# A change to a kernel

A Trainium2 kernel in Tile. Each change is traced through the code before it is run; then its result is given, and at the end why.

## The inputs

From the reference program:

~~~python
D_MODEL = 1024
BATCH = 1
SEQ = 1024
DEPTH = 1
DEC_BATCH = 8
DEC_SEQ = 4
PAST_LEN = 512
PAGE_SIZE = 128
MIX_WIDTH = D_MODEL
ATTN_WIDTH = MIX_WIDTH // 2
SSM_WIDTH = MIX_WIDTH - ATTN_WIDTH
HEAD_DIM = 64
N_HEADS = ATTN_WIDTH // HEAD_DIM
SSM_GROUP = 16
N_GROUPS = SSM_WIDTH // SSM_GROUP
STATE_DIM = 64
D_FF = 4 * D_MODEL
PLE_DIM = 256
Q_BLOCK = 128
IN_WIDTH = 3 * ATTN_WIDTH + N_HEADS + SSM_WIDTH
ALPHA = (2.0 * DEPTH) ** 0.25
BETA = (8.0 * DEPTH) ** -0.25
LN_EPS = 1e-5
FGATE_BIAS = 3.0
DT_MIN = 1e-3
DT_MAX = 1e-1
NEG_INF = -1e30
kernel_name = "fox_s5_parallel_heads_deepnorm_step"
~~~

The reference program's inputs, by name, type and shape:

~~~text
x_prompt: float32 [1, 1024, 1024]
x_sample: float32 [8, 4, 1024]
cache_k: float32 [1, 40, 128, 8, 64]
cache_v: float32 [1, 40, 128, 8, 64]
cache_logf: float32 [1, 40, 128, 8]
state_re: float32 [1, 8, 32, 64]
state_im: float32 [1, 8, 32, 64]
page_table: int32 [8, 4]
p_prompt: float32 [1, 1, 1024, 256]
p_sample: float32 [1, 8, 4, 256]
ln_in_g: float32 [1024]
ln_in_b: float32 [1024]
w_in: float32 [1, 1024, 2056]
b_f: float32 [1, 8]
lam_re: float32 [1, 32, 64]
lam_im: float32 [1, 32, 64]
log_dt: float32 [1, 32]
b_re: float32 [1, 32, 64, 16]
b_im: float32 [1, 32, 64, 16]
c_re: float32 [1, 32, 16, 64]
c_im: float32 [1, 32, 16, 64]
d_skip: float32 [1, 32, 16]
w_glu: float32 [1, 512, 512]
b_glu: float32 [1, 512]
w_out: float32 [1, 1024, 1024]
ln1_g: float32 [1, 1024]
ln1_b: float32 [1, 1024]
w_up: float32 [1, 1024, 4096]
w_down: float32 [1, 4096, 1024]
w_pe: float32 [1, 256, 1024]
w_pg: float32 [1, 1024, 1024]
b_pg: float32 [1, 1024]
ln2_g: float32 [1, 1024]
ln2_b: float32 [1, 1024]
~~~

## The kernel

This version passes the check below. Parts that the changes do not touch are left out, as marked.

~~~python
from contextlib import ExitStack
import numpy as np
import concourse.bass as bass
import concourse.tile as tile
from concourse import mybir
F32 = mybir.dt.float32
F32R = mybir.dt.float32r
I32 = mybir.dt.int32
U32 = mybir.dt.uint32
AF = mybir.ActivationFunctionType
ALU = mybir.AluOpType
AX = mybir.AxisListType
PSUM = bass.MemoryType.PSUM
DRAM = bass.MemoryType.DRAM
D = 1024
T = 1024
NS = 32
NT = T + NS
KD = D // 128
CH = NT // 3
HN = NT // 2
PC = NT // 4
H = 8
HD = 64
AW = 512
L = 8
NC = T // L
CB = NC + 8
NG = 32
GH = 16
FF = 4096
ALPHA = float(2.0 ** 0.25)
EPS = 1e-5
NEG = -1e30
TWO_PI = 6.283185307179586
MAGIC = 12582912.0
# ... lines 37 to 60 left out
def fox_s5_step(tc, a, o):
    nc = tc.nc
    V, S, G, PE, SY = nc.vector, nc.scalar, nc.gpsimd, nc.tensor, nc.sync
    ctx = ExitStack()
    def pool(name, bufs=1, stack=ctx, side="left", space=None):
        if space is DRAM:
            return stack.enter_context(tc.tile_pool(name=name, bufs=bufs, space=space))
        kw = {} if space is None else {"space": space}
        return stack.enter_context(tc.tile_pool(name=name, bufs=bufs, side=side, reuse_waits="tile", **kw))
    def tt(e, out, x, y, op):
        e.tensor_tensor(out, x, y, op=op)
    def ts(e, out, x, s1, op0, s2=None, op1=None):
        if op1 is None:
            e.tensor_scalar(out, x, s1, None, op0=op0)
        else:
            e.tensor_scalar(out, x, s1, s2, op0=op0, op1=op1)
    def stt(out, x, s, y, op0, op1):
        V.scalar_tensor_tensor(out=out, in0=x, scalar=s, in1=y, op0=op0, op1=op1)
    def f(x):
        return x.bitcast(F32)
    MUL, ADD, SUB, MAX, MIN = ALU.mult, ALU.add, ALU.subtract, ALU.max, ALU.min
# ... lines 82 to 85 left out
    def psum(name, **bufs):
        if cur:
            cur["ctx"].close()
        cur["ctx"] = ExitStack()
        cur["pool"] = pool(name, stack=cur["ctx"], space=PSUM)
        cur["bufs"] = bufs
    def bank2(name, tag="w"):
        return cur["pool"].tile([128, 2, 512], F32, tag=tag, name=name, bufs=cur["bufs"][tag])
    def bank(name="x", tag="b"):
        return cur["pool"].tile([128, 512], F32, tag=tag, name=name, bufs=cur["bufs"][tag])
    psum("psA", w=2, b=2, f=2)
    cst = cp.tile([128, OM], F32, name="cst")
    ident = cst[:, IDENT:IDENT + 128]
    hd = dp.tile([NT, D], F32, name="hd")
    qd = dp.tile([2, AW, NT], F32, name="qd")
    kkd = dp.tile([2, AW, NT], F32, name="kkd")
    vd = dp.tile([NT, AW], F32, name="vd")
    mixd = dp.tile([D, NT], F32, name="mixd")
    ud = dp.tile([4, 128, L * CB], F32, name="ud")
    yd = dp.tile([4, 128, L * CB], F32, name="yd")
    kd = dp.tile([NG, GH, 128], F32, name="kd")
    rld = dp.tile([H, T], F32, name="rld")
    mxd = dp.tile([H, 2, 8, 128], F32, name="mxd")
    cad = dp.tile([H, 10, T], F32, name="cad")
    pfd = dp.tile([8, H, 512], F32, name="pfd")
    lfd = dp.tile([8, H, 4], F32, name="lfd")
    w_in = a["w_in"][0]
    tiles = [(i * 128, 128) for i in range(8)] + [(T, NS)]
    mh = cp.tile([128, 1], F32, name="mh")
    V.memset(mh, -0.5)
    def tok_rows(prompt, sample, t0, r):
        return prompt[t0:t0 + r] if t0 < T else sample
    x_p, x_s = a["x_prompt"][0], a["x_sample"].rearrange("b t d -> (b t) d")
    def col128(vec, n, name, p=cp):
        t = p.tile([128, n], F32, name=name)
        SY.dma_start(out=t, in_=vec.rearrange("(k p) -> p k", p=128))
        return t
    def bcast(vec, name, p):
        t = p.tile([128, D], F32, name=name)
        SY.dma_start(out=t, in_=vec.rearrange("(o d) -> o d", o=1).broadcast_to([128, D]))
        return t
    def load_w(ap, nk=8, hi_eng=None):
        raw = wp.tile([128, nk, 128], F32, tag="raw", name="raw", bufs=2)
        SY.dma_start(out=raw, in_=ap.rearrange("(k p) c -> p k c", p=128))
        hi = wp.tile([128, nk, 128], F32R, tag="whi", name="whi", bufs=2)
        lo = wp.tile([128, nk, 128], F32R, tag="wlo", name="wlo", bufs=2)
        S.copy(hi, raw)
        tt(V, lo, raw, f(hi), SUB)
        return hi, lo
    def mm3(outs, w, x, nk):
        whi, wlo = w
        xhi, xlo = x
        for out, c0, n in outs:
            for k in range(nk):
                for i, (wt, xt) in enumerate(((whi, xhi), (whi, xlo), (wlo, xhi))):
                    PE.matmul(out, lhsT=wt[:, k], rhs=xt[:, k, c0:c0 + n],
                              start=(k == 0 and i == 0), stop=(k == nk - 1 and i == 2))
    def dense(w, x, nk, n=CH, last=CH):
        p2, p1 = bank2("mm2"), bank("mm1")
        mm3([(p2[:, 0, :n], 0, n), (p2[:, 1, :n], n, n), (p1[:, :last], 2 * n, last)], w, x, nk)
        return p2[:, :, :n], p1[:, :last]
    def ln_norm(p, halves, r):
        st = p.tile([128, 2, 6], F32, tag="lnst", name="st", bufs=3)
        for j, x in enumerate(halves):
            V.bn_stats(out=st[:r, j, :], in_=x)
        mv = p.tile([128, 2], F32, tag="lnmv", name="mv", bufs=3)
        V.bn_aggr(out=mv[:r], in_=st[:r])
        rs = p.tile([128, 1], F32, tag="lnrs", name="rs", bufs=3)
        ts(V, rs[:r], mv[:r, 1:2], EPS, ADD)
        tt(G, rs[:r], rs[:r], mh[:r], ALU.pow)
        nb = p.tile([128, 1], F32, tag="lnnb", name="nb", bufs=3)
        stt(nb[:r], mv[:r, 0:1], -1.0, rs[:r], MUL, MUL)
        return nb, rs
    hctx = ExitStack()
    hp = pool("hT", stack=hctx)
    hhi = hp.tile([128, KD, NT], F32R, name="hhi")
    hlo = hp.tile([128, KD, NT], F32R, name="hlo")
    with ExitStack() as st0:
        lp = pool("ln0", stack=st0, side="right")
        def load_x(i):
            t0, r = tiles[i]
            xt = lp.tile([128, D], F32, tag="x", name="xt", bufs=3)
            SY.dma_start(out=xt[:r], in_=tok_rows(x_p, x_s, t0, r))
            return xt
        xts = [load_x(0)]
        SY.dma_start(out=ident, in_=a["consts"][:, IDENT:IDENT + 128])
        g_b = bcast(a["ln_in_g"], "lng", lp)
        b_b = bcast(a["ln_in_b"], "lnb", lp)
        wvh = lp.tile([128, KD, AW], F32R, name="wvh")
        wvl = lp.tile([128, KD, AW], F32R, name="wvl")
        for k in range(0, KD, 2):
            raw = wp.tile([128, 2, AW], F32, tag="raw", name="rawv", bufs=2)
# ... lines 178 to 182 left out
        for i, (t0, r) in enumerate(tiles):
            xt = xts[i] if i < 3 else load_x(i)
            nb, rs = ln_norm(lp, [xt[:r, :512], xt[:r, 512:]], r)
            ht = lp.tile([128, D], F32, tag="h", name="ht", bufs=2)
# ... lines 187 to 200 left out
            vs = lp.tile([128, AW], F32, tag="v", name="vs", bufs=2)
# ... lines 202 to 204 left out
    SY.dma_start(out=cst[:, TRI:OM], in_=a["consts"][:, TRI:OM])
# ... lines 206 to 213 left out
    with ExitStack() as st1:
        sc = pool("ssmc", stack=st1)
        sp = pool("ssm", 1, stack=st1, side="right")
        NP2 = 2 * HD
        def bc(x, shape, *axes):
            for ax in axes:
                x = x.unsqueeze(ax)
            return x.broadcast_to(shape)
        def small(name):
            return sc.tile([128, NG], F32, name=name)
        def flip(name="xps"):
            return bank(name, "f")
        lamt = sc.tile([64, 2, 64], F32, name="lamt")
# ... lines 227 to 231 left out
        lam = sc.tile([128, 2, NG], F32, name="lam")
# ... lines 233 to 235 left out
        SY.dma_start(out=ldt, in_=a["log_dt"].broadcast_to([128, NG]))
        def exp_acc(x, name):
            n, r, q = small(name + "n"), small(name + "r"), small(name + "q")
            ni = sc.tile([128, NG], I32, name=name + "i")
# ... lines 240 to 258 left out
        def wrap(x, name):
            n, r = small(name + "n"), small(name + "r")
            ts(V, n, x, 1.0 / TWO_PI, MUL, MAGIC, ADD)
            ts(V, n, n, MAGIC, SUB)
            stt(r, n, -C1, x, MUL, ADD)
            stt(r, n, -C2, r, MUL, ADD)
            stt(r, n, -C3, r, MUL, ADD)
            ts(V, r, r, 3.1415925, MIN, -3.1415925, MAX)
            return r
        hpi = sc.tile([128, 1], F32, name="hpi")
        V.memset(hpi, float(np.pi / 2))
        dt = exp_acc(ldt, "dt")
        th, mg = small("th"), small("mg")
# ... lines 272 to 276 left out
        S.activation(out=sn, in_=thr, func=AF.Sin)
        S.activation(out=cs, in_=thr, func=AF.Abs)
        S.activation(out=cs, in_=cs, func=AF.Sin, scale=-1.0, bias=hpi)
        pr = sc.tile([128, 9, NG], F32, name="pr")
        pi = sc.tile([128, 9, NG], F32, name="pi")
# ... lines 282 to 285 left out
        ta = sc.tile([128, 4, NG], F32, name="ta")
# ... lines 287 to 296 left out
        den, nr, cr_, ci_, tb = small("den"), small("nr"), small("cfr"), small("cfi"), small("tb")
# ... lines 298 to 311 left out
        bbr, bbi = (sc.tile(sh, F32, name=n) for n in ("bbr", "bbi"))
        bri = ep.tile([128, 2, NG, GH], F32, tag="e", name="bri")
        bre, bim = bri[:, 0], bri[:, 1]
        tc1 = ep.tile(sh, F32, tag="kt", name="tc1", bufs=1)
# ... lines 316 to 324 left out
        p1, p2 = (sc.tile([128, 9, NG], F32, name=n) for n in ("p1", "p2"))
        q1, q2 = (sc.tile([128, L, NG], F32, name=n) for n in ("q1", "q2"))
# ... lines 327 to 336 left out
        crr, cii = (sc.tile([128, NG, GH], F32, name=n) for n in ("crr", "cii"))
        for dst, nm in ((crr, "c_re"), (cii, "c_im")):
            ct = ep.tile([128, 4, 2, HD], F32, tag="e", name="ct")
# ... lines 340 to 345 left out
        h0 = sc.tile([128, 8, NG], F32, name="h0")
        h0w = sc.tile([128, 8, NG], F32, name="h0w")
        for dst, order in ((h0, ("state_re", "state_im")), (h0w, ("state_im", "state_re"))):
            t = ep.tile([128, 2, 2, HD], F32, tag="e", name="h0t")
# ... lines 350 to 355 left out
        fs = sc.tile([128, 8, NG], F32, name="fs")
        a4 = sc.tile([128, 2, NG], F32, name="a4")
# ... lines 358 to 364 left out
        hlast = sc.tile([128, NG], F32, name="hlast")
# ... lines 366 to 372 left out
        fr, fh, fl_ = (sc.tile([128, 16], F32, name=n) for n in ("fr", "fh_", "fl_"))
        fhr = sc.tile([128, 16], F32R, name="fhr")
        m8p = sc.tile([128, 16], F32, name="m8p")
# ... lines 376 to 384 left out
        def tables(m):
            tcos = sp.tile(sh, F32, tag="tcos", name="tcos")
            tsin = sp.tile(sh, F32, tag="tsin", name="tsin")
            q = slice(4 * m, 4 * m + 4)
            t1, t2 = (sp.tile(sh, F32, tag=n, name=n) for n in ("ra", "rb"))
            tt(V, t1, bc(fh[:, q], sh, 2), bc(iota, sh, 1), MUL)
            tt(V, t2, bc(fl_[:, q], sh, 2), bc(iota, sh, 1), MUL)
            n = sp.tile(sh, F32, tag="rc", name="rn")
# ... lines 393 to 402 left out
        dsk = sc.tile([128, 8], F32, name="dsk")
# ... lines 404 to 407 left out
        def operators(m):
            gs = slice(8 * m, 8 * m + 8)
            def outer(x, y, n):
                xb = x[:, gs].unsqueeze(2).broadcast_to([128, 8, n, GH])
                yb = y[:, :, gs].rearrange("p j g -> p g j").unsqueeze(3).broadcast_to([128, 8, n, GH])
                return xb, yb
            pt_ = sp.tile([128, 8, 9, GH], F32, tag="pts", name="pts", bufs=2)
            tmp = sp.tile([128, 8, 9, GH], F32, tag="cat", name="cat", bufs=1)
# ... lines 416 to 419 left out
            ab = sp.tile([128, 8, L, GH], F32, tag="ab", name="ab", bufs=1)
            abt = sp.tile([128, 8, L, GH], F32, tag="cat", name="abt", bufs=1)
# ... lines 422 to 424 left out
            q_ = sp.tile([128, 8, 128], F32, tag="qt", name="qt", bufs=2)
# ... lines 426 to 431 left out
            bs = sp.tile([128, 8, 32], F32, tag="bs", name="bs")
# ... lines 433 to 442 left out
            ks = sp.tile([128, 2, 128], F32, tag="ks", name="ks", bufs=1)
# ... lines 444 to 449 left out
            tp = sp.tile([128, 8, 128], F32, tag="toep", name="toep", bufs=2)
# ... lines 451 to 455 left out
        def chunks(w):
            for c in range(3):
                ps = bank("mmc", ptag[0])[:, :CH]
                mm3([(ps, c * CH, CH)], w, (hhi, hlo), KD)
                yield c, ps
        u_t = {}
        def project_u(m):
            w = load_w(w_in[:, 3 * AW + H + 128 * m:3 * AW + H + 128 * (m + 1)])
            us = sp.tile([128, L, CB], F32, tag="us", name="us", bufs=1)
# ... lines 465 to 473 left out
            ut = sp.tile([128, 8, CB], F32, tag="ut", name="ut", bufs=2)
# ... lines 475 to 478 left out
        def mixer(m):
            ut, q_, pt_, tp = u_t.pop(m), qt.pop(m), pts.pop(m), toep.pop(m)
            q4 = slice(4 * m, 4 * m + 4)
            xs = sp.tile([128, 4, 2, CB], F32, tag="xs", name="xs")
# ... lines 483 to 494 left out
            xa, xb, ra, rb = (sp.tile(sh, F32, tag=n, name=n) for n in ("xa", "xb", "ra", "rb"))
# ... lines 496 to 501 left out
            rm = sp.tile(sh, F32, tag="rc", name="rm")
# ... lines 503 to 509 left out
            hs = sp.tile([128, 4, 2, NC + 1], F32, tag="hs", name="hs")
            G.memset(hs[:, :, :, 0:1], 0.0)
            ha, hb = (sp.tile(sh, F32, tag=n, name=n) for n in ("ra", "rb"))
            ra, rb = (sp.tile(sh, F32, tag=n, name=n) for n in ("rc", "rd"))
# ... lines 514 to 525 left out
            yg = sp.tile([128, 8, CB], F32, tag="us", name="yg")
# ... lines 527 to 546 left out
        if True:
            rawf = sp.tile([128, KD, H], F32, tag="ra", name="rawf")
            SY.dma_start(out=rawf, in_=w_in[:, 3 * AW:3 * AW + H].rearrange("(k p) c -> p k c", p=128))
            wf = sp.tile([128, KD, 40], F32R, tag="xs", name="wf")
# ... lines 551 to 553 left out
            bf = sc.tile([8, 1], F32, name="bf")
            SY.dma_start(out=bf, in_=a["b_f"].rearrange("o h -> h o"))
            fx = ep.tile([8, 3, CH], F32, tag="e", name="fx")
# ... lines 557 to 568 left out
            A, B, C, Dd = (sp.tile([128, 72], F32, tag=t, name=n) for n, t in
# ... lines 570 to 585 left out
            lf = ep.tile([8, NT], F32, tag="e", name="lf")
# ... lines 587 to 597 left out
            one = sp.tile([8, T], F32, tag="qt", name="one", bufs=2)
            G.memset(one, 1.0)
            c_ = ep.tile([8, T], F32, tag="e", name="csum")
            V.tensor_tensor_scan(out=c_, data0=one, data1=lf[:, 0:T], initial=0.0, op0=MUL, op1=ADD)
            cx = ep.tile([128, T], F32R, tag="e", name="cx")
# ... lines 603 to 609 left out
        ks_t = cp.tile([128, 4, NS], F32, name="kst")
        qs_t = cp.tile([128, 4, NS], F32, name="qst")
        def project_k(m):
            w = load_w(w_in[:, AW + 128 * m:AW + 128 * (m + 1)])
            ke = ep.tile([128, NT], F32, tag="e", name="ke")
            for c, ps in chunks(w):
                cs_ = slice(c * CH, (c + 1) * CH)
                kh = ep.tile([128, CH], F32R, tag="eh", name="kh")
                kl = ep.tile([128, CH], F32R, tag="el", name="kl")
# ... lines 619 to 625 left out
            for u in range(3):
                kt = ep.tile([128, 4, 128], F32, tag="kt", name="kt", bufs=1)
# ... lines 628 to 638 left out
        def project_q(m):
            w = load_w(w_in[:, 128 * m:128 * (m + 1)])
            for c, ps in chunks(w):
                cs_ = slice(c * CH, (c + 1) * CH)
                qh = ep.tile([128, CH], F32R, tag="eh", name="qh")
                ql = ep.tile([128, CH], F32R, tag="el", name="ql")
                S.mul(qh, ps, -0.125)
                stt(ql, ps, -0.125, f(qh), MUL, SUB)
                SY.dma_start(out=qd[0, 128 * m:128 * m + 128, cs_], in_=f(qh))
                SY.dma_start(out=qd[1, 128 * m:128 * m + 128, cs_], in_=f(ql))
            tt(G, qs_t[:, m], f(qh[:, CH - NS:CH]), f(ql[:, CH - NS:CH]), ADD)
# ... lines 650 to 660 left out
        so = sc.tile([128, 3, 128], F32, name="so")
# ... lines 662 to 676 left out
    msk = ap_.tile([128, 512], F32, name="msk", bufs=1)
    G.memset(msk[:, 0:384], 0.0)
    G.tensor_copy(msk[:, 384:512], cst[:, TRI:TRI + 128])
    lsum = ap_.tile([128, H, 12], F32, name="lsum", bufs=1)
    def maxima(h):
        hs_ = slice(h * 64, h * 64 + 64)
        qa = aq_.tile([128, T], F32R, tag="qa", name="qa", bufs=3)
        qb = aq_.tile([128, T], F32R, tag="qb", name="qb", bufs=3)
        ka = aq_.tile([128, T], F32R, tag="ka", name="ka", bufs=3)
        kb = aq_.tile([128, T], F32R, tag="kb", name="kb", bufs=3)
# ... lines 687 to 689 left out
        SY.dma_start(out=f(qb[0:64]), in_=qd[1, hs_, 0:T])
        SY.dma_start(out=f(kb[0:64]), in_=kkd[0, hs_, 0:T])
        SY.dma_start(out=f(qb[64:68]), in_=cad[h, 0:4])
        SY.dma_start(out=f(kb[64:70]), in_=cad[h, 4:10])
        at[h] = (qa, qb, ka, kb)
        nm = ap_.tile([128, 8], F32, tag="nm", name="nm")
        for i in range(8):
            W = 128 * (i + 1)
# ... lines 698 to 700 left out
            if nb == 2:
                nm1 = ap_.tile([128, 1], F32, tag="nm1", name="nm1")
# ... lines 703 to 719 left out
        mx = ap_.tile([8, 2, 128], F32R, tag="mx", name="mx")
        S.mul(mx[:, 0], t, -1.0)
        stt(mx[:, 1], t, -1.0, f(mx[:, 0]), MUL, SUB)
        SY.dma_start(out=mxd[h].rearrange("a i c -> i a c"), in_=f(mx))
        SY.dma_start(out=f(qb[68:70]), in_=mxd[h].rearrange("a i c -> a (i c)"))
        yield
    def values(h):
        hs_ = slice(h * 64, h * 64 + 64)
        qa, qb, ka, kb = at.pop(h)
        vr = aq_.tile([128, 8, HD], F32, tag="vr", name="vr")
        SY.dma_start(out=vr, in_=vd[0:T].rearrange("(i p) c -> p i c", p=128)[:, :, hs_])
        vv = aq_.tile([128, 8, 2, HD], F32R, tag="vv", name="vv")
# ... lines 732 to 734 left out
        for j in range(8):
            q0 = 128 * j
            ps_ = {}
            for u, (lo, hi) in enumerate(((q0, 512), (max(q0, 512), T))):
# ... lines 739 to 746 left out
                pe = ap_.tile([128, 512], F32, tag="pe", name="pe", bufs=4)[:, 0:n]
                S.activation(out=pe, in_=ps, func=AF.Exp, scale=-1.0)
                ph = ap_.tile([128, 512], F32R, tag="ph", name="ph", bufs=4)[:, 0:n]
                V.tensor_copy(ph, pe)
                pl = ap_.tile([128, 512], F32R, tag="pl", name="pl", bufs=4)[:, 0:n]
                tt(G, pl, pe, f(ph), SUB)
                ps_[u] = (ph, pl)
            for u, (lo, hi) in enumerate(((q0, 512), (max(q0, 512), T))):
# ... lines 755 to 761 left out
                if j == last:
                    ol = ap_.tile([64, 512], F32, tag="ol", name="ol", bufs=1)
                    S.copy(ol, po[u][64:128])
                    oh = ap_.tile([64, 512], F32, tag="oh", name="oh")
# ... lines 766 to 768 left out
    at = {}
    ahead = (x for h in range(H) for x in maxima(h))
    def steps(n):
        for _ in range(n):
            next(ahead, None)
# ... lines 774 to 780 left out
    rl = ap_.tile([128, H, 8], F32, name="rl", bufs=1)
# ... lines 782 to 785 left out
    rlt = ap_.tile([64, 128], F32, name="rlt", bufs=1)
    S.copy(rlt, t)
    SY.dma_start(out=rld.rearrange("h (i c) -> (h i) c", c=128), in_=rlt)
    hctx.close()
    with ExitStack() as st1:
        bp = pool("smp", 2, stack=st1)
        om_c = bp.tile([128, 512], F32, name="om_c", bufs=1)
        SY.dma_start(out=om_c, in_=a["consts"][:, OM:END])
        pt32 = a["page_table"].rearrange("b p -> (b p)").bitcast(I32).rearrange("(n w) -> n w", w=2)[:, 0:1]
        idx = bp.tile([32, 1], I32, name="idx", bufs=1)
        SY.dma_start(out=idx, in_=pt32)
        idr = bp.tile([1, 32], I32, name="idr", bufs=1)
        SY.dma_start(out=idr, in_=pt32.rearrange("n w -> w n"))
        pf = bp.tile([32, 128, H], F32, name="pf", bufs=1)
        G.indirect_dma_start(out=pf.rearrange("n t h -> n (t h)"), out_offset=None,
                             in_=a["cache_logf"][0].rearrange("n t h -> n (t h)"),
                             in_offset=bass.IndirectOffsetOnAxis(ap=idx.bitcast(U32), axis=0))
        pfh = bp.tile([32, H, 128], F32, name="pfh", bufs=1)
# ... lines 804 to 806 left out
        c_ = bp.tile([64, 516], F32, name="c_", bufs=1)
        SY.dma_start(out=c_[:, 0:512], in_=pfd.rearrange("b h t -> (b h) t"))
        SY.dma_start(out=c_[:, 512:516], in_=lfd.rearrange("b h t -> (b h) t"))
        on = bp.tile([64, 516], F32, name="on", bufs=1)
        G.memset(on, 1.0)
        cc = bp.tile([64, 516], F32, name="cc", bufs=1)
        V.tensor_tensor_scan(out=cc, data0=on, data1=c_, initial=0.0, op0=MUL, op1=ADD)
        nc_ = bp.tile([64, 516], F32, name="nc_", bufs=1)
        ts(V, nc_, cc, -1.0, MUL)
        qbd = bp.tile([128, 8, 4, 32], F32, name="qbd", bufs=1)
# ... lines 817 to 820 left out
        vsm = bp.tile([NS, AW], F32, name="vsm", bufs=1)
        SY.dma_start(out=vsm, in_=vd[T:NT])
        oT = bp.tile([128, 4, NS], F32, name="oT", bufs=1)
        for half in range(2):
            sel = cst[0:64, SEL + half * 128:SEL + half * 128 + 128]
            kTs = []
            for b4 in range(4):
                b = half * 4 + b4
                kT = bp.tile([128, 4, 4, 128], F32, tag="kT", name="kT", bufs=4)
                for g in range(4):
                    kp = bp.tile([128, AW], F32, tag="kp", name="kp", bufs=3)
# ... lines 832 to 859 left out
            cq = bp.tile([128, 4], F32, tag="cq", name="cq")
            tt(V, cq, pn[:, 4:8], cst[:, QM:QM + 4], MUL)
            cq1 = bp.tile([128, 1], F32, tag="cq1", name="cq1")
            V.tensor_reduce(out=cq1, in_=cq, axis=AX.X, op=ADD)
            p = bp.tile([128, 516], F32, tag="p", name="p")
            ts(V, p[:, 0:512], ps, cq1, ADD)
            stt(p[:, 512:516], pn[:, 0:4], cq1, cst[:, NM:NM + 4], ADD, ADD)
            nm = bp.tile([128, 1], F32, tag="nm", name="nm")
            V.tensor_reduce(out=nm, in_=p, axis=AX.X, op=MAX, negate=True)
            ll = bp.tile([128, 1], F32, tag="ll", name="ll")
# ... lines 870 to 872 left out
            pT = bp.tile([128, 4, 128], F32, tag="pT", name="pT", bufs=1)
# ... lines 874 to 877 left out
            pe = bp.tile([128, 8, 4], F32, tag="pe", name="pe")
# ... lines 879 to 882 left out
            pnT = bp.tile([32, 128], F32, tag="pnT", name="pnT")
            S.copy(pnT, t[0:32, 0:128])
            po = bank("po", "f")
            for g in range(5):
                for b4 in range(4):
# ... lines 888 to 892 left out
                    vp = bp.tile([128, AW], F32, tag="vp", name="vp", bufs=4)
# ... lines 894 to 899 left out
            om = bp.tile([128, AW], F32, tag="om", name="om", bufs=1)
# ... lines 901 to 906 left out
        SY.dma_start(out=mixd[0:AW, T:NT].rearrange("(k p) c -> p k c", p=128), in_=oT)
    with ExitStack() as st1:
        gp = pool("glu", stack=st1)
        NB = L * CB
        yh = gp.tile([128, 4, NB], F32R, name="yh")
        yl = gp.tile([128, 4, NB], F32R, name="yl")
        for m in range(4):
            yf = gp.tile([128, NB], F32, tag="yf", name="yf", bufs=2)
# ... lines 915 to 917 left out
        for m in range(4):
            w = load_w(a["w_glu"][0][:, 128 * m:128 * m + 128], nk=4)
            sg = gp.tile([128, NB], F32, tag="sg", name="sg", bufs=2)
# ... lines 921 to 925 left out
            yf = gp.tile([128, NB], F32, tag="yf", name="yf2", bufs=2)
            SY.dma_start(out=yf, in_=yd[m])
            mo = gp.tile([128, NT], F32, tag="mo", name="mo")
# ... lines 929 to 934 left out
    ed = dp.tile([D, NT], F32, name="ed")
    with ExitStack() as st2:
        pp = pool("ple", stack=st2, side="right")
        peh = pp.tile([128, 2, NT], F32R, name="peh")
        pel = pp.tile([128, 2, NT], F32R, name="pel")
        for i, (t0, r) in enumerate(tiles):
            pt_ = pp.tile([128, 256], F32, tag="p", name="pt", bufs=3)
# ... lines 942 to 948 left out
        for m in range(8):
            w = load_w(a["w_pe"][0][:, 128 * m:128 * m + 128], nk=2)
            em = pp.tile([128, NT], F32, tag="em", name="em", bufs=2)
# ... lines 952 to 959 left out
    h1ctx = ExitStack()
    h1p = pool("h1", stack=h1ctx, side="right")
    h1bctx = ExitStack()
    h1b = pool("h1b", stack=h1bctx, side="right")
    ub = {}
    for kh, th in ((0, 0), (1, 0), (1, 1), (0, 1)):
        p = h1b if (kh, th) == (0, 1) else h1p
        ub[kh, th] = [p.tile([128, 4, HN], F32R, name=f"u{n}{kh}{th}") for n in "hl"]
    with ExitStack() as st1:
        wop = pool("wo", stack=st1, side="right")
        op = pool("out", 2, stack=st1)
        woh = wop.tile([128, KD, D], F32R, name="woh")
        wol = wop.tile([128, KD, D], F32R, name="wol")
        for k in range(KD):
            raw = op.tile([128, D], F32, tag="rawo", name="rawo")
# ... lines 975 to 978 left out
        def finish():
            z, t0, r = pend.pop(0)
            u_ = op.tile([128, KD, 128], F32, tag="u", name="u", bufs=1)
# ... lines 982 to 996 left out
        for i, (t0, r) in enumerate(tiles):
            ht = op.tile([128, D], F32, tag="ht", name="ht")
            SY.dma_start(out=ht[:r], in_=hd[t0:t0 + r])
            pss = [bank("pso") for c in range(2)]
            for k0 in (0, 4):
                mx = op.tile([128, 4, 128], F32, tag="mx", name="mx")
                SY.dma_start(out=mx[:, :, :r], in_=mixv[:, k0:k0 + 4, t0:t0 + r])
                if k0 == 0 and t0 < T:
                    rb = op.tile([128, 4, 128], F32, tag="rb", name="rb")
# ... lines 1006 to 1009 left out
                mh_ = op.tile([128, 4, 128], F32R, tag="mxh", name="mxh")
                ml_ = op.tile([128, 4, 128], F32R, tag="mxl", name="mxl")
# ... lines 1012 to 1019 left out
            z = op.tile([128, D], F32, tag="z", name="z", bufs=3)
# ... lines 1021 to 1030 left out
    accd = [dp.tile([128, NT], F32, name=f"accd{i}") for i in range(KD)]
    gd = [dp.tile([256, NT], F32, name=f"gd{i}") for i in range(FF // 256)]
    psum("psG", w=4)
    tctx = ExitStack()
    tp_ = pool("comb", stack=tctx)
    tb = [[tp_.tile([128, 4, HN], F32R, name=f"t{n}{j}") for n in "hl"] for j in range(4)]
    def split(x, hi, lo, e=V):
        S.copy(hi, x)
        tt(e, lo, x, f(hi), SUB)
    with ExitStack() as st1:
        pp = pool("gate", stack=st1, side="right")
        for k in range(4):
            x, y = [pp.tile([128, 2, HN], F32, tag=f"x{j}", name="x", bufs=2) for j in range(2)]
            for th in range(2):
                for kh, z in enumerate((x, y)):
                    uh, ul = ub[kh, th]
                    tt(G, z[:, th], f(uh[:, k]), f(ul[:, k]), ADD)
            x11, x12, x21, x22 = x[:, 0], x[:, 1], y[:, 0], y[:, 1]
            tt(G, x11, x12, x11, SUB)
            tt(G, x12, x22, x12, SUB)
            tt(G, x22, x22, x11, SUB)
            tt(G, x21, x21, x22, SUB)
            for t, (hi, lo) in zip((x11, x22, x12, x21), tb):
                split(t, hi[:, k], lo[:, k])
        for m in range(8):
            w = load_w(a["w_pg"][0][:, 128 * m:128 * m + 128])
            sg = pp.tile([128, NT], F32, tag="sg", name="sgp", bufs=2)
# ... lines 1058 to 1067 left out
            em = pp.tile([128, NT], F32, tag="em", name="emr", bufs=2)
            SY.dma_start(out=em, in_=ed[128 * m:128 * m + 128])
            tt(V, em, em, sg, MUL)
            h1 = pp.tile([128, 2, HN], F32, tag="h1", name="h1t", bufs=2)
# ... lines 1072 to 1074 left out
            stt(em, h1.rearrange("p a n -> p (a n)"), ALPHA, em, MUL, ADD)
            SY.dma_start(out=accd[m], in_=em)
    h1bctx.close()
    def sums(p, x11, x12, x21, x22, n):
        s1, s2, s3, s4 = (p.tile([128, n, 128], F32, tag=f"s{j}", name="s") for j in range(4))
        tt(G, s1, x21, x22, ADD)
        tt(G, s2, s1, x11, SUB)
        tt(G, s3, x11, x21, SUB)
        tt(G, s4, x12, s2, SUB)
        return s1, s2, s3, s4
    def ring(p, x, n, bufs, e=V):
        hi = p.tile([128, n, 128], F32R, tag="ah", name="ah", bufs=bufs)
        lo = p.tile([128, n, 128], F32R, tag="al", name="al", bufs=bufs)
        split(x, hi, lo, e)
        return hi, lo
    def wraw():
        return (wp.tile([128, 8, 128], d, tag=t, name=t, bufs=2)
                for t, d in (("raw", F32), ("whi", F32R), ("wlo", F32R)))
    def product(ps, w, x, n, start):
        for k in range(n):
            for j, (wt, xt) in enumerate(((w[0], x[0]), (w[0], x[1]), (w[1], x[0]))):
                for p in range(2):
                    PE.matmul(ps[p][:, :PC], lhsT=wt[:, k], rhs=xt[:, k, p * PC:(p + 1) * PC],
                              start=(start and k == 0 and j == 0), stop=(k == n - 1 and j == 2), skip_group_check=True)
    psum("psU", a=2, b=4, c=2)
    xs_ = (ub[0, 0], tb[1], ub[1, 0], tb[0], tb[2], ub[1, 1], tb[3])
    NP_ = FF // 256
    with ExitStack() as st1:
        up_ = pool("up", stack=st1, side="right")
        for i in range(NP_):
            r0, hi, lo = wraw()
            r1 = up_.tile([128, KD, 128], F32, tag="raw", name="raw1", bufs=2)
# ... lines 1107 to 1113 left out
            ca, cb = (up_.tile([128, NT], F32, tag=n, name=n) for n in ("ca", "cb"))
            tl = lambda n: [up_.tile([128, PC], F32, tag=f"{n}{p}", name=n) for p in range(2)]
            p1, p5, u2, v = (tl(n) for n in ("p1", "p5", "u2", "v"))
            at = lambda x, h, p: x[:, h * HN + p * PC:h * HN + (p + 1) * PC]
            product(pa, ws[0], xs_[0], 4, True)
            for p in range(2):
                S.copy(p1[p], pa[p][:, :PC])
            product(pb, ws[1], xs_[1], 4, True)
            for p in range(2):
                tt(V, u2[p], pb[p][:, :PC], p1[p], ADD)
            product(pa, ws[2], xs_[2], 4, False)
            for p in range(2):
                S.copy(at(ca, 0, p), pa[p][:, :PC])
            product(pc, ws[3], xs_[3], 4, True)
            for p in range(2):
                S.copy(p5[p], pc[p][:, :PC])
            product(pb, ws[4], xs_[4], 4, False)
            for p in range(2):
                tt(V, v[p], pb[p][:, :PC], p1[p], ADD)
                tt(G, at(cb, 1, p), v[p], p5[p], ADD)
            product(pc, ws[5], xs_[5], 4, False)
            for p in range(2):
                tt(V, at(ca, 1, p), pc[p][:, :PC], u2[p], ADD)
            product(pb, ws[6], xs_[6], 4, False)
            for p in range(2):
                tt(V, at(cb, 0, p), pb[p][:, :PC], p1[p], ADD)
            for z, c in ((i, ca), (i + NP_, cb)):
                stt(c, c, 0.0, c, MAX, MUL)
                SY.dma_start(out=gd[z // 2][z % 2 * 128:z % 2 * 128 + 128], in_=c)
    h1ctx.close()
    tctx.close()
    psum("psD", b=8)
    NG_ = NP_ // 2
    pctx = ExitStack()
    pap = pool("pacc", stack=pctx)
    P1, P6, P7, P5, P2, P3, P4, P8 = range(8)
    pacc = [pap.tile([128, 8, HN], F32, name=f"pacc{m}") for m in range(4)]
    for m in range(4):
        for u in range(2):
            SY.dma_start(out=pacc[m][:, P2 + 2 * u:P4 + 2 * u], in_=accd[m + 4 * u].rearrange("p (a n) -> p a n", a=2))
    acc = [pacc[m % 4][:, P2 + m // 4 * 2:P4 + m // 4 * 2].rearrange("p a n -> p (a n)") for m in range(KD)]
    dctx = ExitStack()
    dn = pool("down", stack=dctx, side="right")
    gctx = ExitStack()
    dg = pool("downg", stack=gctx, side="right")
    def put(x, e=V):
        hi = dn.tile([128, 2, HN], F32R, tag="xh", name="xh", bufs=8)
        lo = dn.tile([128, 2, HN], F32R, tag="xl", name="xl", bufs=8)
        split(x, hi, lo, e)
        return hi, lo
    def gload(gr):
        res = []
        for z in (gr, gr + NG_):
            g = dg.tile([128, 2, NT], F32, tag="g", name="g", bufs=3)
            SY.dma_start(out=g, in_=gd[z].rearrange("(k p) t -> p k t", p=128))
            res += [g[:, :, 0:HN], g[:, :, HN:NT]]
        return res
    def q(x, fh, dh):
        return x.rearrange("p (f k h) c -> p f k h c", f=2, k=2)[:, fh, :, dh]
    def dload(gr, m):
        raw, hi, lo = wraw()
        for j, z in enumerate((2 * gr, 2 * gr + NP_)):
            for dh in range(2):
                d0 = (4 * dh + m) * 128
                SY.dma_start(out=q(raw, j, dh),
                             in_=a["w_down"][0][z * 128:z * 128 + 256, d0:d0 + 128].rearrange("(k p) c -> p k c", p=128))
        return raw, hi, lo
    for gr in range(NG_ - 1):
        x11, x12, x21, x22 = gload(gr)
        xs_ = {P1: put(x11), P2: put(x21), P3: put(x22)}
        tt(G, x11, x12, x11, SUB)
        xs_[P5] = put(x11)
        tt(G, x12, x22, x12, SUB)
        xs_[P7] = put(x12, V)
        tt(G, x22, x22, x11, SUB)
        xs_[P6] = put(x22)
        tt(G, x21, x21, x22, SUB)
        xs_[P4] = put(x21, V)
        for m in range(4):
            raw, hi, lo = dload(gr, m)
            split(raw, hi, lo)
            ss = sums(dg, q(raw, 0, 0), q(raw, 1, 0), q(raw, 0, 1), q(raw, 1, 1), 2)
            s1, s2, s3, s4 = (ring(dn, x, 2, 8, V) for x in ss)
            x11, x12, x22 = ((q(hi, fh, dh), q(lo, fh, dh)) for fh, dh in ((0, 0), (1, 0), (1, 1)))
            for j, w in ((P1, x11), (P2, x12), (P3, s4), (P5, s1), (P7, s3), (P6, s2), (P4, x22)):
                ps = [bank("pd") for p in range(2)]
                product(ps, w, xs_[j], 2, True)
# ... lines 1201 to 1206 left out
            if gr == NG_ - 2:
                x = pacc[m]
                for n, (o, z) in enumerate(((P6, P1), (P2, P1), (P3, P5), (P7, P6), (P3, P6), (P4, P7), (P8, P5), (P8, P7))):
                    tt((V, G, G, V, V, V, G, G)[n], x[:, o], x[:, o], x[:, z], ADD)
    x11, x12, x21, x22 = gload(NG_ - 1)
    xs_ = [(put(x11), put(x21)), (put(x12), put(x22))]
    gctx.close()
    ws = []
    for m in range(4):
        raw, hi, lo = dload(NG_ - 1, m)
        if m < 2:
            split(raw, hi, lo)
            ws.append([[(q(hi, fh, dh), q(lo, fh, dh)) for fh in range(2)] for dh in range(2)])
        else:
            ws.append([[ring(dn, q(raw, fh, dh), 2, 8) for fh in range(2)] for dh in range(2)])
    psum("psL", w=2, b=4)
    with ExitStack() as st1:
        lp = pool("ln2", 2, stack=st1, side="right")
        g_b = bcast(a["ln2_g"][0], "l2g", lp)
        b_b = bcast(a["ln2_b"][0], "l2b", lp)
        done = 0
        for c0 in range(0, NT, PC):
# ... lines 1229 to 1239 left out
            for t0, r in tiles[done:]:
# ... lines 1241 to 1244 left out
                for k in range(KD):
                    PE.transpose(ps[:r, k // 4, (k % 4) * 128:(k % 4) * 128 + 128], acc[k][:, t0:t0 + r], ident)
                nb, rs = ln_norm(lp, [ps[:r, 0], ps[:r, 1]], r)
                z = lp.tile([128, D], F32, tag="z", name="z")
                S.activation(out=z[:r].rearrange(dv, c=2), in_=ps[:r], func=AF.Identity, scale=rs[:r], bias=nb[:r])
                tt(V, z[:r], z[:r], g_b[:r], MUL)
                tt(G, z[:r], z[:r], b_b[:r], ADD)
                SY.dma_start(out=tok_rows(a["o_yp"], a["o_ys"], t0, r), in_=z[:r])
    dctx.close()
    pctx.close()
    cur["ctx"].close()
    ctx.close()
_INS = ["x_prompt", "x_sample", "cache_k", "cache_v", "cache_logf", "state_re", "state_im", "page_table",
# ... lines 1258 to 1260 left out
_OUTS = [("o_yp", (T, D), (1, T, D)), ("o_ys", (NS, D), (8, 4, D)),
# ... lines 1262 to 1265 left out
def kernel(**inputs):
# ... lines 1267 to 1270 left out
    for name in _INS + ["consts"]:
# ... lines 1272 to 1275 left out
        a[name] = nc.dram_tensor(f"in_{name}_dram", x.shape, mybir.dt.from_np(x.dtype), kind="ExternalInput").ap()
    for name, shape, _ in _OUTS:
        a[name] = nc.dram_tensor(f"out_{name}_dram", shape, F32, kind="ExternalOutput").ap()
# ... lines 1279 to 1283 left out
~~~

## The check

Each version is built for the chip and then run in the instruction-level simulator with its race detector on. The run must end, and the outputs must be finite and agree with the reference within bounds. A version can fail by a data race, a semaphore race, a deadlock, NaN or inf, wrong values, a read of memory that it has not written, or a refusal by the build. The simulator fills memory that was never written with NaN and refuses most reads of bytes that still belong to an earlier tile. Tile gives a tile its slot at its first write; tiles of one tag take their slots in the order in which the code first writes them, while other ready work may be reordered; a deadlock over slots is found when the kernel is built.

## Change 1, to the kernel above

~~~diff
--- before.py
+++ after.py
@@ -960,9 +960,9 @@
     h1ctx = ExitStack()
     h1p = pool("h1", stack=h1ctx, side="right")
     h1bctx = ExitStack()
-    h1b = pool("h1b", stack=h1bctx, side="right")
+    h1b = pool("h1b", stack=h1bctx)
     ub = {}
-    for kh, th in ((0, 0), (1, 0), (1, 1), (0, 1)):
+    for kh, th in ((1, 1), (0, 0), (1, 0), (0, 1)):
         p = h1b if (kh, th) == (0, 1) else h1p
         ub[kh, th] = [p.tile([128, 4, HN], F32R, name=f"u{n}{kh}{th}") for n in "hl"]
     with ExitStack() as st1:
@@ -1032,26 +1032,13 @@
     gd = [dp.tile([256, NT], F32, name=f"gd{i}") for i in range(FF // 256)]
     psum("psG", w=4)
     tctx = ExitStack()
-    tp_ = pool("comb", stack=tctx)
+    tp_ = pool("comb", stack=tctx, side="right")
     tb = [[tp_.tile([128, 4, HN], F32R, name=f"t{n}{j}") for n in "hl"] for j in range(4)]
     def split(x, hi, lo, e=V):
         S.copy(hi, x)
         tt(e, lo, x, f(hi), SUB)
     with ExitStack() as st1:
-        pp = pool("gate", stack=st1, side="right")
-        for k in range(4):
-            x, y = [pp.tile([128, 2, HN], F32, tag=f"x{j}", name="x", bufs=2) for j in range(2)]
-            for th in range(2):
-                for kh, z in enumerate((x, y)):
-                    uh, ul = ub[kh, th]
-                    tt(G, z[:, th], f(uh[:, k]), f(ul[:, k]), ADD)
-            x11, x12, x21, x22 = x[:, 0], x[:, 1], y[:, 0], y[:, 1]
-            tt(G, x11, x12, x11, SUB)
-            tt(G, x12, x22, x12, SUB)
-            tt(G, x22, x22, x11, SUB)
-            tt(G, x21, x21, x22, SUB)
-            for t, (hi, lo) in zip((x11, x22, x12, x21), tb):
-                split(t, hi[:, k], lo[:, k])
+        pp = pool("gate", stack=st1)
         for m in range(8):
             w = load_w(a["w_pg"][0][:, 128 * m:128 * m + 128])
             sg = pp.tile([128, NT], F32, tag="sg", name="sgp", bufs=2)
@@ -1074,6 +1061,20 @@
                 tt(G, h1[:, th], f(uh[:, m % 4]), f(ul[:, m % 4]), ADD)
             stt(em, h1.rearrange("p a n -> p (a n)"), ALPHA, em, MUL, ADD)
             SY.dma_start(out=accd[m], in_=em)
+            if m < 4:
+                k = m
+                x, y = [pp.tile([128, 2, HN], F32, tag=f"x{j}", name="x") for j in range(2)]
+                for th in range(2):
+                    for kh, z in enumerate((x, y)):
+                        uh, ul = ub[kh, th]
+                        tt(G, z[:, th], f(uh[:, k]), f(ul[:, k]), ADD)
+                x11, x12, x21, x22 = x[:, 0], x[:, 1], y[:, 0], y[:, 1]
+                tt(G, x11, x12, x11, SUB)
+                tt(G, x12, x22, x12, SUB)
+                tt(G, x22, x22, x11, SUB)
+                tt(G, x21, x21, x22, SUB)
+                for t, (hi, lo) in zip((x11, x22, x12, x21), tb):
+                    split(t, hi[:, k], lo[:, k])
     h1bctx.close()
     def sums(p, x11, x12, x21, x22, n):
         s1, s2, s3, s4 = (p.tile([128, n, 128], F32, tag=f"s{j}", name="s") for j in range(4))
@@ -1083,10 +1084,9 @@
         tt(G, s4, x12, s2, SUB)
         return s1, s2, s3, s4
     def ring(p, x, n, bufs, e=V):
-        hi = p.tile([128, n, 128], F32R, tag="ah", name="ah", bufs=bufs)
-        lo = p.tile([128, n, 128], F32R, tag="al", name="al", bufs=bufs)
-        split(x, hi, lo, e)
-        return hi, lo
+        x_ = p.tile([128, 2, n, 128], F32R, tag="a", name="a", bufs=bufs)
+        split(x, x_[:, 0], x_[:, 1], e)
+        return x_[:, 0], x_[:, 1]
     def wraw():
         return (wp.tile([128, 8, 128], d, tag=t, name=t, bufs=2)
                 for t, d in (("raw", F32), ("whi", F32R), ("wlo", F32R)))
@@ -1100,7 +1100,7 @@
     xs_ = (ub[0, 0], tb[1], ub[1, 0], tb[0], tb[2], ub[1, 1], tb[3])
     NP_ = FF // 256
     with ExitStack() as st1:
-        up_ = pool("up", stack=st1, side="right")
+        up_ = pool("up", stack=st1)
         for i in range(NP_):
             r0, hi, lo = wraw()
             r1 = up_.tile([128, KD, 128], F32, tag="raw", name="raw1", bufs=2)
@@ -1115,56 +1115,53 @@
             tl = lambda n: [up_.tile([128, PC], F32, tag=f"{n}{p}", name=n) for p in range(2)]
             p1, p5, u2, v = (tl(n) for n in ("p1", "p5", "u2", "v"))
             at = lambda x, h, p: x[:, h * HN + p * PC:h * HN + (p + 1) * PC]
-            product(pa, ws[0], xs_[0], 4, True)
-            for p in range(2):
-                S.copy(p1[p], pa[p][:, :PC])
-            product(pb, ws[1], xs_[1], 4, True)
-            for p in range(2):
-                tt(V, u2[p], pb[p][:, :PC], p1[p], ADD)
-            product(pa, ws[2], xs_[2], 4, False)
-            for p in range(2):
-                S.copy(at(ca, 0, p), pa[p][:, :PC])
-            product(pc, ws[3], xs_[3], 4, True)
-            for p in range(2):
-                S.copy(p5[p], pc[p][:, :PC])
-            product(pb, ws[4], xs_[4], 4, False)
-            for p in range(2):
-                tt(V, v[p], pb[p][:, :PC], p1[p], ADD)
-                tt(G, at(cb, 1, p), v[p], p5[p], ADD)
-            product(pc, ws[5], xs_[5], 4, False)
-            for p in range(2):
-                tt(V, at(ca, 1, p), pc[p][:, :PC], u2[p], ADD)
-            product(pb, ws[6], xs_[6], 4, False)
-            for p in range(2):
-                tt(V, at(cb, 0, p), pb[p][:, :PC], p1[p], ADD)
+            def evac(n):
+                for p in range(2):
+                    if n == 0:
+                        S.copy(p1[p], pa[p][:, :PC])
+                    elif n == 1:
+                        tt(V, u2[p], pb[p][:, :PC], p1[p], ADD)
+                    elif n == 2:
+                        S.copy(at(ca, 0, p), pa[p][:, :PC])
+                    elif n == 3:
+                        S.copy(p5[p], pc[p][:, :PC])
+                    elif n == 4:
+                        tt(V, v[p], pb[p][:, :PC], p1[p], ADD)
+                        tt(G, at(cb, 1, p), v[p], p5[p], ADD)
+                    elif n == 5:
+                        tt(V, at(ca, 1, p), pc[p][:, :PC], u2[p], ADD)
+                    else:
+                        tt(V, at(cb, 0, p), pb[p][:, :PC], p1[p], ADD)
+            for n in ((0, 2, 1, 3, 4, 5, 6) if i == 0 else (0, 1, 2, 3, 4, 5, 6)):
+                product((pa, pb, pa, pc, pb, pc, pb)[n], ws[n], xs_[n], 4, n in (0, 1, 3))
+                evac(n)
             for z, c in ((i, ca), (i + NP_, cb)):
                 stt(c, c, 0.0, c, MAX, MUL)
                 SY.dma_start(out=gd[z // 2][z % 2 * 128:z % 2 * 128 + 128], in_=c)
+    tctx.close()
     h1ctx.close()
-    tctx.close()
     psum("psD", b=8)
     NG_ = NP_ // 2
-    pctx = ExitStack()
-    pap = pool("pacc", stack=pctx)
+    dctx = ExitStack()
+    dw = pool("downw", stack=dctx)
+    pap = pool("pacc", stack=dctx)
+    dn = pool("down", stack=dctx, side="right")
     P1, P6, P7, P5, P2, P3, P4, P8 = range(8)
-    pacc = [pap.tile([128, 8, HN], F32, name=f"pacc{m}") for m in range(4)]
-    for m in range(4):
-        for u in range(2):
-            SY.dma_start(out=pacc[m][:, P2 + 2 * u:P4 + 2 * u], in_=accd[m + 4 * u].rearrange("p (a n) -> p a n", a=2))
+    pacc = {m: (dn if m == 3 else pap).tile([128, 8, HN], F32, name=f"pacc{m}") for m in (3, 0, 1, 2)}
     acc = [pacc[m % 4][:, P2 + m // 4 * 2:P4 + m // 4 * 2].rearrange("p a n -> p (a n)") for m in range(KD)]
-    dctx = ExitStack()
-    dn = pool("down", stack=dctx, side="right")
-    gctx = ExitStack()
-    dg = pool("downg", stack=gctx, side="right")
+    gn = [0]
+    def gslot(shape):
+        n = gn[0] % 3
+        gn[0] += 1
+        return dn.tile(shape, F32, tag=f"g{n}", name="g")
     def put(x, e=V):
-        hi = dn.tile([128, 2, HN], F32R, tag="xh", name="xh", bufs=8)
-        lo = dn.tile([128, 2, HN], F32R, tag="xl", name="xl", bufs=8)
-        split(x, hi, lo, e)
-        return hi, lo
+        xx = dn.tile([128, 2, 2, HN], F32R, tag="x", name="x", bufs=8)
+        split(x, xx[:, 0], xx[:, 1], e)
+        return xx[:, 0], xx[:, 1]
     def gload(gr):
         res = []
         for z in (gr, gr + NG_):
-            g = dg.tile([128, 2, NT], F32, tag="g", name="g", bufs=3)
+            g = gslot([128, 2, NT])
             SY.dma_start(out=g, in_=gd[z].rearrange("(k p) t -> p k t", p=128))
             res += [g[:, :, 0:HN], g[:, :, HN:NT]]
         return res
@@ -1184,16 +1181,20 @@
         tt(G, x11, x12, x11, SUB)
         xs_[P5] = put(x11)
         tt(G, x12, x22, x12, SUB)
-        xs_[P7] = put(x12, V)
+        xs_[P7] = put(x12, G)
         tt(G, x22, x22, x11, SUB)
         xs_[P6] = put(x22)
         tt(G, x21, x21, x22, SUB)
-        xs_[P4] = put(x21, V)
+        xs_[P4] = put(x21, G)
         for m in range(4):
             raw, hi, lo = dload(gr, m)
+            if gr == 0:
+                for u in range(2):
+                    SY.dma_start(out=pacc[m][:, P2 + 2 * u:P4 + 2 * u],
+                                 in_=accd[m + 4 * u].rearrange("p (a n) -> p a n", a=2))
             split(raw, hi, lo)
-            ss = sums(dg, q(raw, 0, 0), q(raw, 1, 0), q(raw, 0, 1), q(raw, 1, 1), 2)
-            s1, s2, s3, s4 = (ring(dn, x, 2, 8, V) for x in ss)
+            ss = sums(dw, q(raw, 0, 0), q(raw, 1, 0), q(raw, 0, 1), q(raw, 1, 1), 2)
+            s1, s2, s3, s4 = (ring(dw, x, 2, 8, G) for x in ss)
             x11, x12, x22 = ((q(hi, fh, dh), q(lo, fh, dh)) for fh, dh in ((0, 0), (1, 0), (1, 1)))
             for j, w in ((P1, x11), (P2, x12), (P3, s4), (P5, s1), (P7, s3), (P6, s2), (P4, x22)):
                 ps = [bank("pd") for p in range(2)]
@@ -1210,7 +1211,6 @@
                     tt((V, G, G, V, V, V, G, G)[n], x[:, o], x[:, o], x[:, z], ADD)
     x11, x12, x21, x22 = gload(NG_ - 1)
     xs_ = [(put(x11), put(x21)), (put(x12), put(x22))]
-    gctx.close()
     ws = []
     for m in range(4):
         raw, hi, lo = dload(NG_ - 1, m)
@@ -1218,12 +1218,14 @@
             split(raw, hi, lo)
             ws.append([[(q(hi, fh, dh), q(lo, fh, dh)) for fh in range(2)] for dh in range(2)])
         else:
-            ws.append([[ring(dn, q(raw, fh, dh), 2, 8) for fh in range(2)] for dh in range(2)])
+            ws.append([[ring(dw, q(raw, fh, dh), 2, 8) for fh in range(2)] for dh in range(2)])
     psum("psL", w=2, b=4)
     with ExitStack() as st1:
-        lp = pool("ln2", 2, stack=st1, side="right")
-        g_b = bcast(a["ln2_g"][0], "l2g", lp)
-        b_b = bcast(a["ln2_b"][0], "l2b", lp)
+        lp = pool("ln2", 2, stack=st1)
+        gb = gslot([128, 2, NT])
+        for j, x in enumerate((a["ln2_g"][0], a["ln2_b"][0])):
+            SY.dma_start(out=gb[:, j, 0:D], in_=x.rearrange("(o d) -> o d", o=1).broadcast_to([128, D]))
+        g_b, b_b = gb[:, 0, 0:D], gb[:, 1, 0:D]
         done = 0
         for c0 in range(0, NT, PC):
             th = c0 // HN
@@ -1245,13 +1247,13 @@
                 for k in range(KD):
                     PE.transpose(ps[:r, k // 4, (k % 4) * 128:(k % 4) * 128 + 128], acc[k][:, t0:t0 + r], ident)
                 nb, rs = ln_norm(lp, [ps[:r, 0], ps[:r, 1]], r)
-                z = lp.tile([128, D], F32, tag="z", name="z")
+                gn[0] += gn[0] % 3 == 1
+                z = gslot([128, 2, NT])[:, 0, 0:D]
                 S.activation(out=z[:r].rearrange(dv, c=2), in_=ps[:r], func=AF.Identity, scale=rs[:r], bias=nb[:r])
                 tt(V, z[:r], z[:r], g_b[:r], MUL)
                 tt(G, z[:r], z[:r], b_b[:r], ADD)
                 SY.dma_start(out=tok_rows(a["o_yp"], a["o_ys"], t0, r), in_=z[:r])
     dctx.close()
-    pctx.close()
     cur["ctx"].close()
     ctx.close()
 _INS = ["x_prompt", "x_sample", "cache_k", "cache_v", "cache_logf", "state_re", "state_im", "page_table",
~~~

### Trace

1. The hunks in order.
 - `h1b` moves to the left side; the `ub` tiles are declared in a new order.
 - `comb` moves to the right; `gate` moves to the left. The combination block moves into the gate loop under `if m < 4`, with x0/x1 at the pool's `bufs=1`.
 - `ring` uses one tile `a` `[128,2,n,128]` in place of `ah`/`al`.
 - `up` moves left. `evac(n)` replaces the inline evacuations, and trip i=0 runs 0,2,1,3,4,5,6.
 - `tctx` closes before `h1ctx`.
 - `dctx` now holds `downw`, `pacc` (left) and `down` (right); `pacc[3]` lives in `down`.
 - `gslot` rotates tags g0, g1, g2. `put` uses one tile `x`. The `accd` loads move into group 0.
 - Several subtractions move from V to G. `ln2` moves left, with gains, biases and `z` taken from `gslot`.

2. Do the pools still close as stacks? On the left, `h1b` opens, then `out` opens and closes, then `gate` opens and closes, then `h1bctx.close()`, then `up`. On the right, `h1`, then `wo` opens and closes, then `comb`; `tctx.close()` now precedes `h1ctx.close()`, which matches `comb` lying on `h1`. Later `downw`, `pacc`, `ln2` are left and `down` is right; `st1` ends before `dctx.close()`. Both sides nest.

3. Does the moved combination read or spoil anything? It reads `ub[kh, th]` at k = m = 0..3 and writes only `x`, `y` and `tb`; the gate reads `ub`, which stays intact. `ub` is last read through `xs_` in the up phase, whose members (0,0), (1,0), (1,1) lie in `h1`. (0,1) is last read in the gate loop, before `h1bctx.close()`. All four k of `tb` are filled at m=0..3, before `up`. With one buffer, trip k+1 of `x0` waits for the splits of trip k, which are earlier work.
 The loop variables `k`, `th`, `hi`, `lo`, `t`, `z` are rebound, and the printed lines that follow set their own.

4. PSUM in `up`. For i=0: n=0 starts `pa`, `evac(0)` copies it to `p1`, n=2 continues `pa` with start False, `evac(2)` copies to `ca`. Then n=1 starts `pb`, `evac(1)` adds `p1`; n=3 starts `pc`; 4 and 6 continue `pb`, 5 continues `pc`. Each bank has its start first, by `n in (0, 1, 3)`. For i=1 and i=15 the old order stands. The evacuation between two continuing matmuls is a read of a partial sum, which the Trainium skill's PSUM page allows when synchronised; Tile orders the pair. Does swapping 1 and 2 alter a value? `evac(1)` needs `p1` and `pb` only, and `evac(2)` needs `pa` only. `u2` is read at n=5, `p5` at n=4 after n=3. Same results.
 The closure `evac` is called inside its own trip, so it sees that trip's tiles. How `ws` is built is left out; the ring's return value is still a pair of `[128, n, 128]` views.

5. Merged tiles. `x_[:, 0]` is `[128, n, 128]`, and `xx[:, 0]` is `[128, 2, HN]`; `product` indexes `wt[:, k]` and `xt[:, k, p*PC:...]`, both of which fit. Bytes are unchanged: `a` is 2048 × 8 = 16384, as `ah`+`al` was; `x` is 8448 × 8 = 67584.
 Slots of `x`: 7 puts per group in 8 slots. Put 2 of group 1 takes the slot of P1 in group 0, freed by the m=3 product of group 0, which is earlier code. The last group makes 4 puts. Slots of `a`: 4 per m, then 8 in the last group (m=2,3), exactly 8 live at once, with all older ones consumed by products of group 6. `wraw` tiles hi, lo at m=2,3 are never written, so they take no slot, and those of m=0,1 keep the two.

6. G operands. `tt(G, lo, x, f(hi), SUB)` has SBUF operands only: s tiles, `a` tiles, g tiles, x tiles. An F32R result on G already occurs in `tt(G, pl, pe, f(ph), SUB)`. GpSimd's partitions are no issue here, since the operands of these subtractions all start at partition 0, so every core reads its own 16, and Tile adds the waits. Could G block itself? The sub for P7 in group 1 waits on an S copy, which waits on a slot freed by group 0's products; any G work that those need is earlier in the code. No cycle appears.

7. `pacc`. Is each slice loaded before it is added to? In group 0, trip m, DMAs write 4:6 and 6:8 of `pacc[m]` before that trip's products. Slices 0..3 are P1, P6, P7, P5; their first writing is in left-out lines that the diff does not alter. For m=3 the dict gives the tile in `down`; `acc` indexes `pacc[m % 4]` with keys 0..3. The `accd` writes precede and are tracked by Tile. New addresses over `up`, `h1`, `comb` belong to closed pools, and the reuse waits follow those tiles' releases.

8. `gslot` counts. Eight groups take 2 each: indices 0..15. `gb` takes 16, tag g1; its predecessor is index 13, group 6, fully read before. The last group holds 14 (g2) and 15 (g0). `z`: gn=17 gives g2, 18 gives g0, 19 is bumped to 20 giving g2, 21 gives g0, 22 is bumped to 23. So `z` never takes g1, and `gb` survives to the end. The first two `z` wait on the puts of group 7, which end earlier.
 Are unwritten bytes read? `gb[:, j, 0:D]` is written by two DMAs for all 128 partitions and read in `0:D`; `z[:r]` is written by the activation before V, G and the DMA read it. The view's inner D is contiguous, so the `c=2` rearrangement holds.

9. Space. Down phase: left 4096 + 16384 + 50688 = 71168; right 16896 + 67584 + 25344 = 109824; sum 180992, the same as before (67584 + 67584 + 16384 + 25344 + 4096). `ln2` now adds to that rather than following a close of `downg`. Its visible tiles are the statistics: st 3×64, mv, rs, nb 3×32 each, 480 bytes, giving 181472. Is there room? The unchanged out phase needs h1+h1b 67584, `wo` 65536, and in `out` at least 8192 + 4096 + 8192 + 4096 + 4096 + 8192 + 12288 = 49152, together 182272 over the same base pools. That exceeds 181472, so visible growth fits. Gate falls by 8448; `up` keeps its sum. Left-out `ln2` lines could hold more tiles, which is residual doubt.

10. Weighing: no fault was found. The riskiest new access is `gb` sharing rotating slots with `z`, closed by `gn[0] += gn[0] % 3 == 1`; next is the tighter `ln2` space, bounded by the out phase. Forecast: the version should pass.

Verdict before the run: it passes the check (chance of passing: 85 in 100).

### Result

The version passed the check.

## Why change 1 passed

A near version deadlocked:

~~~text
DeadlockException: Deadlock detected!
Tile a_16756 (needed by I-16757, InstTensorCopy from kernel.py::1038) is waiting for a slot of tag 'a' (without tag= or offset=, a tile's tag is its name) of pool 'downw' (bufs=6); all of that tag's slots are held by a_16731, a_16734, a_16737, a_16740, a_16750, a_16753.
If the tiles on a line above must be live at the same time, raise bufs= for their tag or give some of them another tag.
  line 1281, in kernel: with tile.TileContext(nc, schedule_with_timeline_sim=True) as tc:
~~~

From that version to this one:

~~~diff
--- before.py
+++ after.py
@@ -1195,5 +1195,5 @@
             split(raw, hi, lo)
             ss = sums(dw, q(raw, 0, 0), q(raw, 1, 0), q(raw, 0, 1), q(raw, 1, 1), 2)
-            s1, s2, s3, s4 = (ring(dw, x, 2, 6, G) for x in ss)
+            s1, s2, s3, s4 = (ring(dw, x, 2, 8, G) for x in ss)
             x11, x12, x22 = ((q(hi, fh, dh), q(lo, fh, dh)) for fh, dh in ((0, 0), (1, 0), (1, 1)))
             for j, w in ((P1, x11), (P2, x12), (P3, s4), (P5, s1), (P7, s3), (P6, s2), (P4, x22)):
@@ -1219,5 +1219,5 @@
             ws.append([[(q(hi, fh, dh), q(lo, fh, dh)) for fh in range(2)] for dh in range(2)])
         else:
-            ws.append([[ring(dw, q(raw, fh, dh), 2, 6) for fh in range(2)] for dh in range(2)])
+            ws.append([[ring(dw, q(raw, fh, dh), 2, 8) for fh in range(2)] for dh in range(2)])
     psum("psL", w=2, b=4)
     with ExitStack() as st1:
~~~

The tight place is tag `a` of pool `downw` in the last group. There m = 2 and m = 3 each call `ring` four times (two `dh` by two `fh`), and `ws` keeps all eight tiles for the products that come after the loop. No product stands between the calls, so in the order of the code all eight are live at once. `ring(dw, q(raw, fh, dh), 2, 8)` gives exactly eight.

The near version passed 6. Its message lists six holders, a_16731 to a_16740 and then a_16750, a_16753, with a_16756 waiting at its copy: four tiles of m = 2, two of m = 3, and the seventh blocked. The jump of 10 from a_16740 to a_16750 leaves no room for the 84 matmuls that part two trips of m in the main loop, so this is the last group. The holders are released only by products later in the code; their exact lines are left out, so why none can free a slot first is likely rather than shown.

The main loop makes four tiles per m and consumes them in that same m.

The deciding rule is in the message: tiles of one tag that must be live at the same time need that many `bufs`. The kernel before the change also gave 8, to `ah` and to `al`.

On a chip. No chip run of this version is shown, and a pass in the simulator leaves that open.

The trace in hindsight. The forecast was right. Step 5 decided it: "8 in the last group (m=2,3), exactly 8 live at once" counts four per m, and the near version's message bears out the count by blocking the seventh tile at six slots. Step 9 left room in `ln2` open because of unprinted lines; the build settles that it fits. Step 7 leaned on left-out lines for the first write of slices 0 to 3, step 4 on the left-out building of `ws` in `up`; the pass settles both for the simulator only. Step 6's short argument against a cycle on G is borne out by the build.

To carry over. When a change merges or resizes a rotating tag, count the tiles that a kept list such as `ws` holds before its first consumer, separately from the steady loop, and compare that count with `bufs`.
